# A change to a kernel

A Trainium2 kernel in Tile for eight cores. Each change is traced through the code before it is run; then its result is given, and at the end why.

## The inputs

From the reference program:

~~~python
D_MODEL = 1024
BATCH = 1
SEQ = 1024
DEPTH = 1
PLE_DIM = 256
D_MIX = D_MODEL
GDN_HEADS = 4
GDN_DK = 128
GDN_DV = 128
GDN_QK_W = GDN_HEADS * GDN_DK
GDN_V_W = GDN_HEADS * GDN_DV
GDN_CONV = 4
GDN_CHUNK = 64
CONF_CH = D_MIX - GDN_V_W
CONF_WIDTH = 31
N_GROUPS = 8
EXPERTS_PER_GROUP = 8
N_EXPERTS = N_GROUPS * EXPERTS_PER_GROUP
TOP_K = 2
D_EXPERT = 256
MOE_BLOCK = 128
EPS = 1e-6
IN_COLS = 2 * GDN_QK_W + 2 * GDN_V_W + 2 * GDN_HEADS + 2 * CONF_CH
kernel_name = 'hybrid_gdn_conformer_hmoe_block'
_drawn_inputs = setup_float32
def setup_float32(seed: int = 0) -> dict:
    key = jax.random.key(0)
    ks = jax.random.split(key, 24)
    f32 = jnp.float32
    def nrm(k, shape, scale):
        return jax.random.normal(k, shape, f32) * scale
    def gain(k, shape):
        return 1.0 + 0.05 * jax.random.normal(k, shape, f32)
    dt = jnp.exp(jax.random.uniform(ks[5], (DEPTH, GDN_HEADS), f32, np.log(1e-3), np.log(1e-1)))
    return {
        'x': nrm(ks[0], (BATCH, SEQ, D_MODEL), 1.0),
        'p': nrm(ks[1], (DEPTH, BATCH, SEQ, PLE_DIM), 1.0),
        'g_mix': gain(ks[2], (DEPTH, D_MODEL)),
        'w_in': nrm(ks[3], (DEPTH, D_MODEL, IN_COLS), D_MODEL ** -0.5),
        'w_conv_qkv': nrm(ks[4], (DEPTH, GDN_CONV, 2 * GDN_QK_W + GDN_V_W), GDN_CONV ** -0.5),
        'a_log': jnp.log(jax.random.uniform(ks[6], (DEPTH, GDN_HEADS), f32, 1.0, 16.0)),
        'dt_bias': dt + jnp.log(-jnp.expm1(-dt)),
        'g_gdn_out': gain(ks[7], (DEPTH, GDN_DV)),
        'b_glu': nrm(ks[8], (DEPTH, 2 * CONF_CH), 0.02),
        'w_conv_dw': nrm(ks[9], (DEPTH, CONF_WIDTH, CONF_CH), CONF_WIDTH ** -0.5),
        'b_conv_dw': nrm(ks[10], (DEPTH, CONF_CH), 0.02),
        'ln_conv_g': gain(ks[11], (DEPTH, CONF_CH)),
        'ln_conv_b': nrm(ks[12], (DEPTH, CONF_CH), 0.02),
        'w_out': nrm(ks[13], (DEPTH, D_MIX, D_MODEL), D_MIX ** -0.5),
        'g_moe': gain(ks[14], (DEPTH, D_MODEL)),
        'w_group_router': nrm(ks[15], (DEPTH, D_MODEL, N_GROUPS), D_MODEL ** -0.5),
        'w_expert_router': nrm(ks[16], (DEPTH, D_MODEL, N_EXPERTS), D_MODEL ** -0.5),
        'w_up': nrm(ks[17], (DEPTH, N_EXPERTS, D_MODEL, 2 * D_EXPERT), D_MODEL ** -0.5),
        'w_down': nrm(ks[18], (DEPTH, N_EXPERTS, D_EXPERT, D_MODEL), D_EXPERT ** -0.5),
        'g_ple': gain(ks[19], (DEPTH, D_MODEL)),
        'w_ple_gate': nrm(ks[20], (DEPTH, D_MODEL, D_MODEL), D_MODEL ** -0.5),
        'w_ple_proj': nrm(ks[21], (DEPTH, PLE_DIM, D_MODEL), PLE_DIM ** -0.5),
        'g_final': gain(ks[22], (D_MODEL,)),
    }
def setup_float32(seed=0):
    import zlib
    import numpy as np
    out = dict(_drawn_inputs(seed))
    spreads = {}
    factors = {'b_glu': 3.714, 'ln_conv_b': 4.496, 'g_ple': 6.908}
    for name, (base, spread) in spreads.items():
        noise = np.random.default_rng([zlib.crc32(name.encode()), seed]).standard_normal(out[name].shape)
        drawn = base * np.exp(spread * noise) if base else spread * noise
        out[name] = __import__('jax').numpy.asarray(drawn.astype(out[name].dtype))
    for name, factor in factors.items():
        out[name] = (out[name] * factor).astype(out[name].dtype)
    return out
def setup_inputs():
    return {k: jnp.asarray(v).astype(jnp.bfloat16) for k, v in setup_float32(0).items()}
~~~

## The kernel

This version passes the check below. Parts that the changes do not touch are left out, as marked.

~~~python
import math
import concourse.bass as bass
from concourse import mybir
from concourse.masks import make_identity
from concourse.libnrt import PhysicalAddress, get_dma_mask_from_physical, logical_to_physical_core_id
A = mybir.AluOpType
F = mybir.ActivationFunctionType
X = mybir.AxisListType
f32 = mybir.dt.float32
bf = mybir.dt.bfloat16
u32 = mybir.dt.uint32
ALL = [list(range(8))]
EPS = 1e-6
CAP = 16
def input_shard_spec():
    h4 = ("core_a", "core_b")
    return {
        "w_conv_dw": (None, None, h4),
        "b_conv_dw": (None, h4),
    }
def kernel(tc, ins, outs):
    nc = tc.nc
    out = outs[0]
    V, S, G, T = nc.vector, nc.scalar, nc.gpsimd, nc.tensor
# ... lines 25 to 34 left out
    with P0c as P0, PSc as PS:
        def ps(tag="ps"):
            return PS.tile([128, 512], f32, name=tag, tag=tag, bufs=5 if tag == "ps" else 3)
        def psb(tag="ps"):
            return PS.tile([128, 1024], bf, name=tag + "b", tag=tag, bufs=5 if tag == "ps" else 3)
        def a2a(o, i, pat="R P S F -> S P R F", rep=False):
            with tc.collective(replica_groups=ALL, shared_outs=[o], sems=1) as cc:
                (recv,) = cc.sems
                if rep:
                    inc = cc.remote_dma_broadcast_einops(o, i, remote_sem=recv, repeat=pat)
                else:
                    inc = cc.remote_dma_broadcast_einops(o, i, remote_sem=recv, rearrange=pat)
                cc.wait_inc(recv, inc, acquire=[o])
        t = lambda n, s, d=bf: P0.tile(s, d, name=n)
        wpp = t("wpp", [128, 2, 1024])
# ... lines 50 to 53 left out
        po = t("po", [128, 256])
        mixc = t("mixc", [128, 8, 64])
        mixg = t("mixg", [128, 8, 64])
        ident = t("ident", [128, 128])
        vT = t("vT", [128, 24], f32)
# ... lines 59 to 69 left out
        pph = t("pph", [128, 1024])
        P1c = tc.sbuf_pool(name="p1", bufs=1)
        P1 = P1c.__enter__()
        q1 = lambda n, s, d=bf: P1.tile(s, d, name=n)
        f2 = lambda n: P1.tile([128, 512], f32, name=n, tag="f2", bufs=4)
        PEc = tc.sbuf_pool(name="pe", bufs=1, side="right")
        PE_ = PEc.__enter__()
        qe = lambda n, s, d=bf: PE_.tile(s, d, name=n)
        wo = q1("wo", [128, 8, 1024])
        xm = PE_.tile([128, 4, 1024], bf, name="xm", tag="xmdw")
        xh = qe("xh", [32, 1024])
        wi = qe("wi", [128, 6, 8, 128])
# ... lines 82 to 93 left out
        def ldw(b):
            nc.sync.dma_start(out=wi[:, b, :, :], in_=wik[:, :, bass.ds(hd * 128 + cols[b], 128)])
        S.dma_start(out=vA[0:8, :], in_=ins["g_mix"][0].rearrange("(k p) -> k p", p=128))
        for i in range(4):
            nc.sync.dma_start(out=xm[:, i, :], in_=x[bass.ds(j * 512 + 128 * i, 128), :])
        S.dma_start(out=wba[:], in_=wik[:, :, 2048:2056])
        S.dma_start(out=al4[:], in_=ins["a_log"][:, :].broadcast_to([128, 4]))
        S.dma_start(out=dt4[:], in_=ins["dt_bias"][:, :].broadcast_to([128, 4]))
# ... lines 102 to 128 left out
        def ldu(e):
            nc.sync.dma_start(out=wu[:, e], in_=wup[bass.ds(pid * 64 + 8 * e, 8)].rearrange("k p c -> p k c"))
        def sel(o, pat, op, base, cm, fill=0.0):
            G.affine_select(o, o, pattern=pat, compare_op=op, fill=fill, base=base, channel_multiplier=cm)
# ... lines 133 to 143 left out
        onef = q1("onef", [128, 128], f32)
# ... lines 145 to 148 left out
        jcol = q1("jcol", [128, 1], f32)
# ... lines 150 to 153 left out
        pv = psb("pf")
        T.transpose(pv[:, 0:8], vA[0:8, :], ident[0:8, 0:8])
        V.tensor_copy(gA[:, 0:8], pv[:, 0:8])
        n1 = qe("n1", [128, 8, 544])
        jk_ = lambda: P1.tile([128, 1024], bf, name="junk", tag="f2", bufs=4)
        def tr_x(src, P, c0, w):
            pt = psb()
            for k in range(8):
                T.transpose(pt[:, k * 128 : k * 128 + w], src[:, k * 128 : k * 128 + 128], ident[0:P, 0:P])
            V.tensor_tensor(
                n1[:, :, c0 : c0 + w],
                pt[:].rearrange("p (k t) -> p k t", k=8)[:, :, 0:w],
                gA[:, 0:8].unsqueeze(2).broadcast_to([128, 8, w]),
                A.mult,
            )
# ... lines 169 to 173 left out
        pba = ps("pf")
# ... lines 175 to 187 left out
        R = qe("R", [128, 544], f32)
        pR = ps("pf")
        for i in range(4):
            T.matmul(pR[:, 128 * i : 128 * i + 128], lhsT=onef[:], rhs=dR[:, i, :], start=True, stop=True)
        pRh = ps("pf")
        T.matmul(pRh[:, 0:32], lhsT=onef[0:32, :], rhs=dRh[:], start=True, stop=True)
        S.activation(R[:, 32:544], pR[:], F.Copy)
        S.activation(R[:, 0:32], pRh[:, 0:32], F.Copy)
        tri = q1("tri", [128, 128], f32)
        G.memset(tri[:], 1.0)
        t3 = tri[:].rearrange("p (b c) -> p b c", b=2)
        sel(t3, [[64, 2], [1, 64]], A.is_ge, 0, -1)
        sel(t3, [[-64, 2], [0, 64]], A.is_ge, 0, 1)
        kst = q1("kst", [128, 128], f32)
        G.memset(kst[:], 1.0)
        sel(kst[:], [[-1, 128]], A.is_gt, 0, 1)
        neg = q1("neg", [128, 128])
# ... lines 205 to 208 left out
        sbd = q1("sbd", [128, 128], f32)
        G.memset(sbd[:], 1.0)
        s3 = sbd[:].rearrange("p (b c) -> p b c", b=2)
        sel(s3, [[-64, 2], [-1, 64]], A.is_gt, 0, 1)
        sel(s3, [[64, 2], [0, 64]], A.is_ge, 63, -1)
        hsel = q1("hsel", [128, 2, 128], f32)
        G.memset(hsel[:], 0.0)
        G.memset(hsel[0:64, 0, :], 1.0)
        G.memset(hsel[64:128, 1, :], 1.0)
        lm = q1("lm", [128, 6, 128])
        G.memset(lm[:], 0.0)
        for li in range(6):
# ... lines 221 to 242 left out
        eg = sc[:, 24:40]
        sk, br2, sq, ngc = sc[:, 40:44], sc[:, 44:48], sc[:, 48:52], sc[:, 52:56]
        gt_ = f2("gt")
        gt = gt_[:].rearrange("p (i c) -> p i c", i=4)
        Dm = q1("Dm", [128, 512], f32)
        Dm3 = Dm[:].rearrange("p (i c) -> p i c", i=4)
        LT = q1("LT", [128, 4, 128])
# ... lines 250 to 254 left out
        vk = q1("vk", [128, 4, 256])
        kd = q1("kd", [128, 2, 4, 128])
# ... lines 257 to 259 left out
        bcv, ggo, bu, bgh = vB2[:, 0:1], vB2[:, 1:2], vB2[:, 2:3], vB2[:, 3:4]
# ... lines 261 to 263 left out
        fz = lambda n: P1.tile([128, 512], f32, name=n, tag="fz", bufs=3)
        wu = t("wu", [128, 8, 8, 512])
        wd = [None]
        def ldu(e):
            nc.sync.dma_start(out=wu[:, e], in_=wup[bass.ds(pid * 64 + 8 * e, 8)].rearrange("k p c -> p k c"))
        def ldd(e):
            nc.sync.dma_start(out=wd[0][:, e], in_=wdn[bass.ds(pid * 16 + 2 * e, 2)].rearrange("k p c -> p k c"))
        def ldue(es, src):
            for e in es:
                G.tensor_copy(wu[0:1, e, 0, 0:1], src)
            for e in es:
                ldu(e)
# ... lines 276 to 280 left out
        AT = q1("AT", [128, 2, 4, 128])
# ... lines 282 to 287 left out
        zs = q1("zs", [128, 512])
# ... lines 289 to 298 left out
        with tc.manual_schedule(engines={mybir.EngineType.PE, mybir.EngineType.DVE, mybir.EngineType.Activation}):
            class Fill:
                def __init__(self, items):
                    self.items, self.pos = items, 0
                def take(self, n):
                    while self.pos < len(self.items):
                        kind, fn = self.items[self.pos]
                        if kind and n <= 0:
                            return
                        n -= kind
                        fn()
                        self.pos += 1
            def mm8(b, hf, tile):
                c = slice(272 * hf, 272 * hf + 272)
                def one(k):
                    if k == 0:
                        tile[0] = ps("pf" if b else "ps")
                    T.matmul(tile[0][:, 0:272], lhsT=wi[:, b, k, :], rhs=n1[:, k, c], start=(k == 0), stop=(k == 7))
                return [(1, lambda k=k: one(k)) for k in range(8)]
            def rawev(b, hf, tile):
                c = slice(272 * hf, 272 * hf + 272)
                return lambda: V.tensor_tensor(raw[:, b, c], tile[0][:, 0:272], R[:, c], A.mult)
            pcs = {}
            def conv4m(b, i):
                if i == 0:
                    pcs[b] = ps("pf" if b else "ps")
                db = [1, 0, 2][b]
                T.matmul(pcs[b][:], lhsT=dq[:, 3 * i + db, :], rhs=raw[:, b, 29 + i : 29 + i + 512], start=(i == 0), stop=(i == 3))
            ths = {}
            def conv4t(b):
                ths[b] = f2("th")
                S.activation(ths[b][:], pcs[b][:], F.Tanh, scale=0.5)
            def conv4v(b):
                dst = vt[:] if b == 2 else kq[:, b, :]
                V.scalar_tensor_tensor(dst, ths[b][:], 1.0, pcs[b][:], A.add, A.mult)
            pvq = psb("pf")
# ... lines 335 to 358 left out
            for kind, fn in mm8(0, 0, tk[0]):
                fn()
            S.activation(bet, bet, F.Tanh, scale=0.5)
            for i in range(4):
                V.tensor_scalar(gt[:, i, :], tri[:], g[:, i : i + 1], None, A.mult)
            rawev(0, 0, tk[0])()
            tv = [[None], [None]]
            FL1 = Fill(mm8(2, 1, tv[1]) + mm8(2, 0, tv[0]))
            FL1.take(3)
# ... lines 368 to 372 left out
            for i in range(4):
                T.matmul(pD[:, 128 * i : 128 * i + 128], lhsT=kst[:], rhs=gt[:, i, :], start=True, stop=False)
                T.matmul(pD[:, 128 * i : 128 * i + 128], lhsT=ident[:], rhs=neg[:], start=False, stop=True)
            conv4v(0)
            S.activation(Dm[:], pD[:], F.Exp)
            k2 = P1.tile([128, 512], bf, name="k2", tag="kq2")
            V.tensor_tensor(k2[:], kT, kT, A.mult)
# ... lines 380 to 382 left out
            ptk = psb("pf")
            for i in range(4):
                T.transpose(ptk[:, 128 * i : 128 * i + 128], kT[:, 128 * i : 128 * i + 128], ident[:])
            k4 = ptk[:, 0:512].rearrange("p (i c) -> p i c", i=4)
            pk = ps()
            for i in range(4):
                T.matmul(pk[:, i : i + 1], lhsT=k2[:, 128 * i : 128 * i + 128], rhs=ones[:, 0:1], start=True, stop=True)
            pg = ps()
            T.matmul(pg[:, 0:4], lhsT=tri[:], rhs=g, start=True, stop=True)
            T.matmul(pg[:, 4:8], lhsT=sbd[:], rhs=g, start=True, stop=True)
            T.matmul(pg[:, 8:12], lhsT=hsel[:, 0, :], rhs=g, start=True, stop=True)
            T.matmul(pg[:, 12:16], lhsT=hsel[:, 1, :], rhs=g, start=True, stop=True)
            S.activation(eg, pg[:, 0:16], F.Exp)
# ... lines 396 to 400 left out
            for gp in range(2):
# ... lines 402 to 408 left out
                FL1.take(5 if gp else 4)
                pt0[gp] = psb()
                for i in (2 * gp, 2 * gp + 1):
                    T.transpose(pt0[gp][:, 128 * (i % 2) : 128 * (i % 2) + 128], Um[:, i, :], ident[:])
                S.activation(Tm[:, r].rearrange("p i c -> p (i c)"), pt0[gp][:, 0:256], F.Copy)
            for li in range(2, 6):
                G.tensor_tensor(Mb[:, li], LT[:], lm[:, li, :].unsqueeze(1).broadcast_to([128, 4, 128]), A.mult)
            G.tensor_tensor(dg[:], ident[:].unsqueeze(1).broadcast_to([128, 8, 128]), eg[:, 8:16].unsqueeze(2).broadcast_to([128, 8, 128]), A.mult)
            dE = P1.tile([128, 4, 128], bf, name="dE", tag="kq2")
            G.tensor_tensor(dE[:], ident[:].unsqueeze(1).broadcast_to([128, 4, 128]), eg[:, 0:4].unsqueeze(2).broadcast_to([128, 4, 128]), A.mult)
            V.tensor_scalar(ngc, eg[:, 0:4], -1.0, None, A.mult)
            FL1.take(99)
            rawev(2, 1, tv[1])()
            rawev(2, 0, tv[0])()
            tq_ = [[None], [None]]
            q0_ = mm8(1, 0, tq_[0])
            FL2 = Fill(mm8(1, 1, tq_[1]) + q0_[:2] + [(0, rawev(1, 1, tq_[1]))] + q0_[2:])
            def vkk(i):
                S.activation(vk[:, i, 128:256], k4[:, i, :], F.Copy, scale=ngc[:, i : i + 1])
            def vkv(i):
                S.activation(vk[:, i, 0:128], ptv[:, 128 * i : 128 * i + 128], F.Copy, scale=sq[:, i : i + 1])
            def kd1(i):
                S.activation(kd[64:128, 1, i, :], k4[64:128, i, :], F.Copy, scale=eg[64:128, 4 + i : 5 + i])
            for li in range(1, 6):
                pPs, pTs, pXs = {}, {}, {}
                for gp in range(2):
                    r = slice(2 * gp, 2 * gp + 2)
                    pPs[gp] = ps()
                    for ii in range(2):
                        i = 2 * gp + ii
                        T.matmul(pPs[gp][:, 128 * ii : 128 * ii + 128], lhsT=Mb[:, li, i, :], rhs=Tm[:, i, :], start=True, stop=True)
                    S.activation(nP[:, r, :].rearrange("p i c -> p (i c)"), pPs[gp][:, 0:256], F.Copy, scale=-1.0)
                if li in (3, 4, 5):
                    FL2.take(1 if li < 5 else 2)
                if li < 5:
                    for gp in range(2):
                        pTs[gp] = ps()
# ... lines 446 to 460 left out
                if li == 1:
                    conv4m(2, 0)
                    conv4m(2, 1)
                    vkk(0)
                    vkk(1)
                    V.tensor_tensor(kd[0:64, 0], k4[0:64], eg[0:64, 4:8].unsqueeze(2).broadcast_to([64, 4, 128]), A.mult)
                if li == 2:
                    conv4m(2, 2)
                    conv4m(2, 3)
                    vkk(2)
                    conv4t(2)
                    vkk(3)
                    conv4v(2)
                if li == 3:
                    FL2.take(3)
                    kd1(0)
                    kd1(1)
                    pvb = psb("pf")
                    T.transpose(pvb[:, 0:28], vB[0:28, :], ident[0:28, 0:28])
                    T.transpose(pvb[:, 64:96], vC[:], ident[0:32, 0:32])
# ... lines 481 to 485 left out
                if li == 4:
                    ptv = psb("pf")
                    for i in range(4):
                        T.transpose(ptv[:, 128 * i : 128 * i + 128], vt[:, 128 * i : 128 * i + 128], ident[:])
                    FL2.take(2)
                    kd1(2)
                    kd1(3)
                    vkv(0)
                if li == 5:
                    vkv(1)
                    vkv(2)
                    vkv(3)
            dwu = PE_.tile([128, 4096], bf, name="dwu", tag="xmdw")
            dw2 = dwu[:, 0:2048].rearrange("p (b g c) -> p b g c", b=2, g=16)
            u2 = dwu[:, 2048:3136].rearrange("p (b t) -> p b t", b=2)
            for hf in range(2):
# ... lines 502 to 506 left out
                )
            G.memset(u2[64:128, :, 543:544], 0.0)
            tg = {}
            def gev(hf):
                c = slice(272 * hf, 272 * hf + 272)
                tg[hf] = fz("tg")
                V.tensor_tensor(tg[hf][:, 0:272], tgt[hf][0][:, 0:272], R[:, c], A.mult)
                S.activation(tg[hf][:, 0:272], tg[hf][:, 0:272], F.Tanh, scale=0.5, bias=bgh)
            def uev(hf):
                c = slice(272 * hf, 272 * hf + 272)
                tu = fz("tu")
                V.tensor_tensor(tu[:, 0:272], tut[hf][0][:, 0:272], R[:, c], A.mult)
                S.activation(tu[:, 0:272], tu[:, 0:272], F.Identity, bias=bu)
                V.scalar_tensor_tensor(u[:, c], tg[hf][:, 0:272], 1.0, tu[:, 0:272], A.add, A.mult)
            tgt, tut = [[None], [None]], [[None], [None]]
            g1, u1, g0, u0 = mm8(4, 1, tgt[1]), mm8(3, 1, tut[1]), mm8(4, 0, tgt[0]), mm8(3, 0, tut[0])
            FL3 = Fill(
                g1 + u1[:3] + [(0, lambda: gev(1))] + u1[3:] + g0[:3] + [(0, lambda: uev(1))] + g0[3:]
                + u0[:3] + [(0, lambda: gev(0))] + u0[3:]
            )
            def mk_uw(gp):
                for i in (2 * gp, 2 * gp + 1):
                    pU = ps()
                    T.matmul(pU[:, 0:256], lhsT=Um[:, i, :], rhs=vk[:, i, :], start=True, stop=True)
                    if i % 2:
                        S.activation(uw[:, i, :], pU[:, 0:256], F.Copy, scale=br2[:, i : i + 1])
                    else:
                        V.tensor_scalar(uw[:, i, :], pU[:, 0:256], br2[:, i : i + 1], None, A.mult)
            def mk_AT(gp):
                for h in range(2):
                    pA = ps()
                    T.matmul(pA[:, 0:256], lhsT=ident[:], rhs=dg[:, 4 * h + 2 * gp : 4 * h + 2 * gp + 2, :], start=True, stop=False, skip_group_check=True)
                    for m in range(2):
                        i = 2 * gp + m
                        T.matmul(pA[:, 128 * m : 128 * m + 128], lhsT=uw[:, i, 128:256], rhs=kd[:, h, i, :], start=False, stop=(m == 1), skip_group_check=True)
                    dst = AT[:, h, 2 * gp : 2 * gp + 2, :].rearrange("p i c -> p (i c)")
                    if h:
                        V.tensor_copy(dst, pA[:, 0:256])
                    else:
                        S.activation(dst, pA[:, 0:256], F.Copy)
            pcv = ps("pf")
            def taps(lo, hi):
                for g_ in range(lo, hi):
                    for b in range(2):
                        T.matmul(pcv[64 * b : 64 * b + 64, :], lhsT=dw2[:, b, g_, :], rhs=u2[:, b, 2 + 2 * g_ : 514 + 2 * g_], start=(g_ == 0), stop=(g_ == 15), tile_position=(0, 64 * b))
            pks = {}
            def kdm(n):
                i, h = n // 2, n % 2
                pks[n] = ps()
                T.matmul(pks[n][:, 0:128], lhsT=kd[:, h, i, :], rhs=uw[:, i, 0:128], start=True, stop=(n == 0))
            def xfm(n):
                i, h = n // 2, n % 2
                pX1 = ps()
                T.matmul(pX1[:, 0:128], lhsT=AT[:, h, i, :], rhs=Xf[:, n, :], start=True, stop=True)
                S.activation(Xf[:, n + 1, :], pX1[:, 0:128], F.Copy)
            mk_uw(0)
            FL2.take(3)
            mk_uw(1)
            FL2.take(99)
            rawev(1, 0, tq_[0])()
# ... lines 567 to 569 left out
            FL3.take(2)
            mk_AT(1)
            kdm(1)
            for i in range(4):
                conv4m(1, i)
            conv4t(1)
            conv4v(1)
            q2 = P1.tile([128, 512], bf, name="q2", tag="kq2")
            for n in range(1, 8):
# ... lines 579 to 585 left out
                    pE = ps("pf")
                    T.matmul(pE[:], lhsT=ones[:], rhs=dE[:].rearrange("p i c -> p (i c)"), start=True, stop=True)
                    G.tensor_tensor(q2[:], qT, qT, A.mult)
                    pGq = ps("pf")
# ... lines 590 to 594 left out
                    pQ = ps("pf")
# ... lines 596 to 598 left out
                else:
                    FL3.take(3)
# ... lines 601 to 604 left out
            for n in range(8):
                T.matmul(pY[:, 64 * n : 64 * n + 64], lhsT=Xf[:, n, :], rhs=Qe[:, 64 * n : 64 * n + 64], start=True, stop=True)
            S.activation(Yt[:], pY[:], F.Copy)
            FL3.take(99)
            pz = ps("pf")
            for k in range(8):
                T.matmul(pz[:], lhsT=wi[:, 5, k, :], rhs=n1[:, k, 32:544], start=(k == 0), stop=(k == 7))
            zr = fz("zr")
            V.tensor_tensor(zr[:], pz[:], R[:, 32:544], A.mult)
            tz = fz("tz")
            uev(0)
            V.tensor_scalar(u[:, 0:32], u[:, 0:32], jcol[:], None, A.mult)
            S.activation(tz[:], zr[:], F.Tanh, scale=0.5)
            pl_ = S.preload_act_table_set("natural_log_exp_and_others")
# ... lines 619 to 623 left out
            pM = ps()
            T.matmul(pM[:], lhsT=e128[:], rhs=q2[:], start=True, stop=False)
            V.tensor_scalar(Sin[:], Sall[:, bass.ds(vsl, 1), :].rearrange("p a b -> p (a b)"), jcol[:], None, A.mult)
            for b in range(2):
                V.tensor_copy(u2[0:64, b, 2:544], u[64 * b : 64 * b + 64, 2:544])
                V.tensor_copy(u2[64:128, b, 2:543], u[64 * b : 64 * b + 64, 3:544])
            V.scalar_tensor_tensor(zs[:], tz[:], 1.0, zr[:], A.add, A.mult)
            T.matmul(po_[:], lhsT=Sin[:], rhs=Yt[:], start=False, stop=True, skip_group_check=True)
            S.activation(o2[:], po_[:], F.Square)
            V.scalar_tensor_tensor(oz[:], po_[:], ggo, zs[:], A.mult, A.mult)
            taps(0, 4)
            T.matmul(pM[:], lhsT=o128[:], rhs=o2[:], start=False, stop=True)
            taps(4, 16)
# ... lines 637 to 641 left out
            inc1 = cc.remote_dma_broadcast_einops(mixg[:], yg[:], remote_sem=cc.sems[2], rearrange="R P S F -> S P R F")
# ... lines 643 to 649 left out
            pS = ps("pf")
# ... lines 651 to 655 left out
            lt_ = P1.tile([128, 512], f32, name="lt", tag="fz", bufs=3)
# ... lines 657 to 664 left out
            V.tensor_scalar(dl, ident[:], v1, None, A.mult)
            cnb_ = P1.tile([128, 512], f32, name="cnb", tag="fz", bufs=3)
            cnb = cnb_[:].rearrange("p (i c) -> p i c", i=4)
            pS2 = ps("pf")
            T.matmul(pS2[:, 0:128], lhsT=onef[:], rhs=dl, start=True, stop=True)
            cn_ = P1.tile([128, 512], f32, name="cn", tag="fz", bufs=3)
            cn = cn_[:].rearrange("p (i c) -> p i c", i=4)
            V.tensor_tensor(cn, mc.rearrange("p (h c) -> p h c", h=4), mu.unsqueeze(1).broadcast_to([128, 4, 128]), A.subtract)
            for h in range(4):
                V.tensor_scalar(cn[:, h, :], cn[:, h, :], vT[:, 16 + h : 17 + h], None, A.mult)
            V.tensor_tensor(cn, cn, pS2[:, 0:128].unsqueeze(1).broadcast_to([128, 4, 128]), A.mult)
            tl_ = P1.tile([128, 512], f32, name="tl", tag="f2", bufs=4)
# ... lines 677 to 684 left out
        PEc.__exit__(None, None, None)
        PWc = tc.sbuf_pool(name="pw", bufs=1, side="right", reuse_waits="tile")
        PW = PWc.__enter__()
        wd[0] = PW.tile([128, 8, 2, 1024], bf, name="wd")
# ... lines 689 to 692 left out
        pT = q1("pT", [128, 2, 128])
        ptp = psb()
        for k in range(2):
            T.transpose(ptp[:, 128 * k : 128 * k + 128], po[:, 128 * k : 128 * k + 128], ident[:])
        if True:
            V.tensor_copy(pT[:].rearrange("p a b -> p (a b)"), ptp[:, 0:256])
        for n in range(2):
            pz2 = ps()
            for k in range(2):
                T.matmul(pz2[:], lhsT=pT[:, k, :], rhs=wpp[:, k, 512 * n : 512 * n + 512], start=(k == 0), stop=(k == 1))
            if True:
                S.activation(pph[:, 512 * n : 512 * n + 512], pz2[:], F.Copy, scale=0.5)
        phs = [ps("pf"), ps("pf")]
# ... lines 706 to 714 left out
        with tc.sbuf_pool(name="p2", bufs=1, reuse_waits="tile") as P2:
            q2_ = lambda n, s, d=bf: P2.tile(s, d, name=n)
            st = q2_("st", [128, 24], f32)
            jk = q2_("jk", [128, 512])
            hb = P2.tile([128, 1024], bf, name="hb", tag="hb")
            hT = P2.tile([128, 8, 128], bf, name="hT", tag="hT")
            def tr_h(src, dst, gv):
                for hf in range(2):
                    pt = psb()
                    for kk in range(4):
                        k = 4 * hf + kk
                        T.transpose(pt[:, 128 * kk : 128 * kk + 128], src[:, 128 * k : 128 * k + 128], ident[:])
                    if hf:
                        V.tensor_tensor(dst[:, 4:8, :], pt[:, 0:512].rearrange("p (k t) -> p k t", k=4), gv[:, 4:8].unsqueeze(2).broadcast_to([128, 4, 128]), A.mult)
                    else:
                        for k in range(4):
                            S.activation(dst[:, k, :], pt[:, 128 * k : 128 * k + 128], F.Copy, scale=gv[:, k : k + 1])
            rst_ = st[:, 2:3]
            xr = P2.tile([128, 1024], bf, name="xr", tag="xrof")
# ... lines 734 to 743 left out
            O = q2_("O", [128, 4, 8, 2, 16])
            def build_O(q):
                src = ps_[:].rearrange("p (c i) -> p c i", c=8)[:, :, 2 * q : 2 * q + 2]
                for ii in range(2):
                    r = V.tensor_tensor(O[:, q, :, ii, :], src[:, :, ii].unsqueeze(2).broadcast_to([128, 8, 16]), iob[:].unsqueeze(1).broadcast_to([128, 8, 16]), A.is_equal)
                return r
# ... lines 750 to 764 left out
            pwm = ps()
            for _ in range(8):
                T.matmul(pwm[:], lhsT=hb[:, 0:128], rhs=hb[:, 0:512], start=True, stop=True)
            S.activation(xr[:], hs[:], F.Copy, scale=rst_)
            G.tensor_tensor(xr[:], xr[:], gmr[:], A.mult)
# ... lines 770 to 789 left out
            with tc.collective(replica_groups=ALL, shared_outs=[r[:] for r in Xr], sems=4) as cc:
                incs = []
                for q in range(4):
                    Xs = P2.tile([128, 8, 8, 32], bf, name="Xs%d" % q, tag="xs", bufs=4)
# ... lines 794 to 816 left out
            pc2 = [ps("pf"), ps("pf")]
            Yps, Yrs, acts = {}, {}, {}
            def up(e):
                xq, io = Xr[e // 2], (e % 2) * 16
                pu = ps()
                for m in (0, 1, 2, 3):
                    for k in range(8):
                        T.matmul(pu[:, 128 * m : 128 * m + 128], lhsT=wu[:, e, k, 128 * m : 128 * m + 128], rhs=xq[:, :, k, io : io + 16], start=(k == 0), stop=(k == 7))
                ta = P2.tile([128, 256], f32, name="ta", tag="ta", bufs=2)
                S.activation(ta[:], pu[:, 0:256], F.Tanh, scale=0.5)
                V.scalar_tensor_tensor(ta[:], ta[:], 1.0, pu[:, 0:256], A.add, A.mult)
                act = P2.tile([128, 2, 128], bf, name="act", tag="act", bufs=2)
                V.tensor_tensor(act[:].rearrange("p a b -> p (a b)"), ta[:], pu[:, 256:512], A.mult)
                acts[e] = act
            def down(e):
                pc, ee = divmod(e, 2)
                if ee == 0:
                    Yps[pc] = P2.tile([128, 2, 1024], bf, name="Yp", tag="xs", bufs=4)
                    Yrs[pc] = P2.tile([128, 2, 1024], bf, name="Yr", tag="yr", bufs=3)
# ... lines 836 to 855 left out
            def comb(pc):
                for n in range(2):
                    for ee in range(2):
                        e = 2 * pc + ee
                        T.matmul(pc2[n][:], lhsT=Gm[:, e, :], rhs=Yrs[pc][:, ee, 512 * n : 512 * n + 512], start=(e == 0), stop=(e == 7))
            def overflow():
                nmax = nc.values_load(cmi[0:1, 0:1], min_val=0, max_val=256)
                with tc.If(nmax > CAP):
                    wuF = [P2.tile([128, 4, 512], bf, name="wuF%d" % a, tag="xs", bufs=4) for a in range(2)]
                    wdF = P2.tile([128, 2, 1024], bf, name="wdF", tag="xs", bufs=4)
                    wx = P2.tile([128, 2048], bf, name="wx", tag="xs", bufs=4)
                    xT = wx[:, 0:1024].rearrange("p (k t) -> p k t", k=8)
                    aF = wx[:, 1024:1280].rearrange("p (k t) -> p k t", k=2)
                    tF = P2.tile([128, 256], f32, name="tF", tag="ta", bufs=2)
                    fo = P2.tile([128, 256], f32, name="fo", tag="ta", bufs=2)
# ... lines 871 to 913 left out
            def gates():
                pct = ps("pf")
# ... lines 916 to 933 left out
                OG = P2.tile([128, 8, 8, 16], bf, name="OG", tag="hb2")
# ... lines 935 to 945 left out
            pwm2 = ps("pf")
# ... lines 947 to 963 left out
            hb2 = P2.tile([128, 1024], bf, name="hb2", tag="hb2")
            hT2 = P2.tile([128, 8, 128], bf, name="hT2", tag="hT")
# ... lines 966 to 975 left out
            pwm3 = ps("pf")
# ... lines 977 to 982 left out
            tq = P2.tile([128, 1024], bf, name="tq", tag="hb")
# ... lines 984 to 996 left out
            of = P2.tile([128, 1024], bf, name="of", tag="xrof")
            oa = [P2.tile([128, 8, 256], bf, name="oa%d" % n, tag="xs", bufs=4) for n in range(4)]
# ... lines 999 to 1023 left out
~~~

## The check

Each version is built for the chip and then run in the instruction-level simulator with its race detector on. The run must end, and the outputs must be finite and agree with the reference within bounds. A version can fail by a data race, a semaphore race, a deadlock, NaN or inf, wrong values, a read of memory that it has not written, or a refusal by the build. The simulator fills memory that was never written with NaN and refuses most reads of bytes that still belong to an earlier tile. Tile gives a tile its slot at its first write; tiles of one tag take their slots in the order in which the code first writes them, while other ready work may be reordered; a deadlock over slots is found when the kernel is built. The race detector takes semaphore waits and drains, with what follows from them, as order. Queue order serves between TensorE's matmuls and transposes, except in the row-tile case below; on another engine it does not order a compute instruction's write after an earlier compute instruction's read, whatever the distance. It also counts as data races, when nothing orders them, two engines on one PSUM bank and 32-partition quadrant, reads included; two matmuls from different row tiles of one tiling mode into one bank and quadrant; and two Pool instructions in which different Q7 cores both read or both write the same 16 partitions, the cores being counted from each operand's start partition. A wait on an engine's compute instruction covers its earlier compute instructions. Most reads of SBUF or PSUM bytes last written under another tensor's name are refused, padding included.

## Change 1, to the kernel above

~~~diff
--- before.py
+++ after.py
@@ -193,12 +193,12 @@
         T.matmul(pRh[:, 0:32], lhsT=onef[0:32, :], rhs=dRh[:], start=True, stop=True)
         S.activation(R[:, 32:544], pR[:], F.Copy)
         S.activation(R[:, 0:32], pRh[:, 0:32], F.Copy)
-        tri = q1("tri", [128, 128], f32)
+        tri = q1("tri", [128, 128])
         G.memset(tri[:], 1.0)
         t3 = tri[:].rearrange("p (b c) -> p b c", b=2)
         sel(t3, [[64, 2], [1, 64]], A.is_ge, 0, -1)
         sel(t3, [[-64, 2], [0, 64]], A.is_ge, 0, 1)
-        kst = q1("kst", [128, 128], f32)
+        kst = q1("kst", [128, 128])
         G.memset(kst[:], 1.0)
         sel(kst[:], [[-1, 128]], A.is_gt, 0, 1)
         neg = q1("neg", [128, 128])
@@ -206,12 +206,12 @@
         n3 = neg[:].rearrange("p (b c) -> p b c", b=2)
         sel(n3, [[64, 2], [1, 64]], A.is_ge, 0, -1, fill=-30000.0)
         sel(n3, [[-64, 2], [0, 64]], A.is_ge, 0, 1, fill=-30000.0)
-        sbd = q1("sbd", [128, 128], f32)
+        sbd = q1("sbd", [128, 128])
         G.memset(sbd[:], 1.0)
         s3 = sbd[:].rearrange("p (b c) -> p b c", b=2)
         sel(s3, [[-64, 2], [-1, 64]], A.is_gt, 0, 1)
         sel(s3, [[64, 2], [0, 64]], A.is_ge, 63, -1)
-        hsel = q1("hsel", [128, 2, 128], f32)
+        hsel = q1("hsel", [128, 2, 128])
         G.memset(hsel[:], 0.0)
         G.memset(hsel[0:64, 0, :], 1.0)
         G.memset(hsel[64:128, 1, :], 1.0)
@@ -242,8 +242,9 @@
         bet, y, ay, g = sc[:, 0:4], sc[:, 4:8], sc[:, 8:12], sc[:, 12:16]
         eg = sc[:, 24:40]
         sk, br2, sq, ngc = sc[:, 40:44], sc[:, 44:48], sc[:, 48:52], sc[:, 52:56]
-        gt_ = f2("gt")
-        gt = gt_[:].rearrange("p (i c) -> p i c", i=4)
+        gt = P1.tile([128, 2, 4, 128], bf, name="gt", tag="f2", bufs=4)
+        gb = q1("gb", [128, 2, 4])
+        gl = q1("gl", [128, 4], f32)
         Dm = q1("Dm", [128, 512], f32)
         Dm3 = Dm[:].rearrange("p (i c) -> p i c", i=4)
         LT = q1("LT", [128, 4, 128])
@@ -359,22 +360,77 @@
             for kind, fn in mm8(0, 0, tk[0]):
                 fn()
             S.activation(bet, bet, F.Tanh, scale=0.5)
+            V.tensor_copy(gb[:, 0], g)
+            V.tensor_tensor(gl[:], g, gb[:, 0], A.subtract)
+            V.tensor_copy(gb[:, 1], gl[:])
+            rawev(0, 0, tk[0])()
             for i in range(4):
-                V.tensor_scalar(gt[:, i, :], tri[:], g[:, i : i + 1], None, A.mult)
-            rawev(0, 0, tk[0])()
-            tv = [[None], [None]]
-            FL1 = Fill(mm8(2, 1, tv[1]) + mm8(2, 0, tv[0]))
-            FL1.take(3)
+                V.tensor_scalar(gt[:, 0, i, :], tri[:], g[:, i : i + 1], None, A.mult)
+                V.tensor_scalar(gt[:, 1, i, :], tri[:], gl[:, i : i + 1], None, A.mult)
+            tv, tq_, tz_ = [[None], [None]], [[None], [None]], [None]
+            tgt, tut = [[None], [None]], [[None], [None]]
+            pg = ps()
+            for a in range(2):
+                for x_, mk in enumerate((tri[:], sbd[:], hsel[:, 0, :], hsel[:, 1, :])):
+                    T.matmul(pg[:, 4 * x_ : 4 * x_ + 4], lhsT=mk, rhs=gb[:, a], start=(a == 0 and x_ == 0), stop=(a == 1 and x_ == 3), skip_group_check=True)
+            S.activation(eg, pg[:, 0:16], F.Exp)
+            def z_one(k):
+                if k == 0:
+                    tz_[0] = ps("pf")
+                T.matmul(tz_[0][:], lhsT=wi[:, 5, k, :], rhs=n1[:, k, 32:544], start=(k == 0), stop=(k == 7))
+            tg = {}
+            def zev():
+                zr = fz("zr")
+                V.tensor_tensor(zr[:], tz_[0][:], R[:, 32:544], A.mult)
+                tz = fz("tz")
+                S.activation(tz[:], zr[:], F.Tanh, scale=0.5)
+                V.scalar_tensor_tensor(zs[:], tz[:], 1.0, zr[:], A.add, A.mult)
+            def gev(hf):
+                c = slice(272 * hf, 272 * hf + 272)
+                tg[hf] = fz("tg")
+                V.tensor_tensor(tg[hf][:, 0:272], tgt[hf][0][:, 0:272], R[:, c], A.mult)
+                S.activation(tg[hf][:, 0:272], tg[hf][:, 0:272], F.Tanh, scale=0.5, bias=bgh)
+            def uev(hf):
+                c = slice(272 * hf, 272 * hf + 272)
+                tu = fz("tu")
+                V.tensor_tensor(tu[:, 0:272], tut[hf][0][:, 0:272], R[:, c], A.mult)
+                S.activation(tu[:, 0:272], tu[:, 0:272], F.Identity, bias=bu)
+                V.scalar_tensor_tensor(u[:, c], tg[hf][:, 0:272], 1.0, tu[:, 0:272], A.add, A.mult)
+            grp = [
+                (mm8(2, 1, tv[1]), rawev(2, 1, tv[1])),
+                (mm8(2, 0, tv[0]), rawev(2, 0, tv[0])),
+                (mm8(1, 1, tq_[1]), rawev(1, 1, tq_[1])),
+                (mm8(1, 0, tq_[0]), rawev(1, 0, tq_[0])),
+                ([(1, lambda k=k: z_one(k)) for k in range(8)], zev),
+                (mm8(4, 1, tgt[1]), lambda: gev(1)),
+                (mm8(3, 1, tut[1]), lambda: uev(1)),
+                (mm8(4, 0, tgt[0]), lambda: gev(0)),
+                (mm8(3, 0, tut[0]), None),
+            ]
+            items, ev = [], None
+            for mms, fn in grp:
+                items += mms[:2] + ([(0, ev)] if ev else []) + mms[2:]
+                ev = fn
+            FL = Fill(items)
+            FL.take(2)
             for i in range(4):
                 conv4m(0, i)
             conv4t(0)
             V.tensor_scalar(bet, bet, 0.5, 0.5, A.mult, A.add)
             pD = ps()
             for i in range(4):
-                T.matmul(pD[:, 128 * i : 128 * i + 128], lhsT=kst[:], rhs=gt[:, i, :], start=True, stop=False)
+                T.matmul(pD[:, 128 * i : 128 * i + 128], lhsT=kst[:], rhs=gt[:, 0, i, :], start=True, stop=False)
+                T.matmul(pD[:, 128 * i : 128 * i + 128], lhsT=kst[:], rhs=gt[:, 1, i, :], start=False, stop=False)
                 T.matmul(pD[:, 128 * i : 128 * i + 128], lhsT=ident[:], rhs=neg[:], start=False, stop=True)
+            FL.take(3)
             conv4v(0)
             S.activation(Dm[:], pD[:], F.Exp)
+            def vkk(i):
+                S.activation(vk[:, i, 128:256], k4[:, i, :], F.Copy, scale=ngc[:, i : i + 1])
+            def vkv(i):
+                S.activation(vk[:, i, 0:128], ptv[:, 128 * i : 128 * i + 128], F.Copy, scale=sq[:, i : i + 1])
+            def kd1(i):
+                S.activation(kd[64:128, 1, i, :], k4[64:128, i, :], F.Copy, scale=eg[64:128, 4 + i : 5 + i])
             k2 = P1.tile([128, 512], bf, name="k2", tag="kq2")
             V.tensor_tensor(k2[:], kT, kT, A.mult)
             pG = ps()
@@ -384,15 +440,14 @@
             for i in range(4):
                 T.transpose(ptk[:, 128 * i : 128 * i + 128], kT[:, 128 * i : 128 * i + 128], ident[:])
             k4 = ptk[:, 0:512].rearrange("p (i c) -> p i c", i=4)
+            V.tensor_scalar(ngc, eg[:, 0:4], -1.0, None, A.mult)
+            for i in range(4):
+                vkk(i)
+            kd1(0)
+            kd1(1)
             pk = ps()
             for i in range(4):
                 T.matmul(pk[:, i : i + 1], lhsT=k2[:, 128 * i : 128 * i + 128], rhs=ones[:, 0:1], start=True, stop=True)
-            pg = ps()
-            T.matmul(pg[:, 0:4], lhsT=tri[:], rhs=g, start=True, stop=True)
-            T.matmul(pg[:, 4:8], lhsT=sbd[:], rhs=g, start=True, stop=True)
-            T.matmul(pg[:, 8:12], lhsT=hsel[:, 0, :], rhs=g, start=True, stop=True)
-            T.matmul(pg[:, 12:16], lhsT=hsel[:, 1, :], rhs=g, start=True, stop=True)
-            S.activation(eg, pg[:, 0:16], F.Exp)
             V.tensor_scalar(sk, pk[:, 0:4], 4 * EPS, None, A.add)
             V.reciprocal(br2, sk)
             V.tensor_tensor(br2, br2, bet, A.mult)
@@ -406,29 +461,20 @@
                 V.tensor_tensor(Mb[:, 0, r], LT[:, r], lmb(0), A.mult)
                 V.tensor_tensor(Um[:, r], ident[:].unsqueeze(1).broadcast_to([128, 2, 128]), Mb[:, 0, r], A.subtract)
                 V.tensor_tensor(Mb[:, 1, r], LT[:, r], lmb(1), A.mult)
-                FL1.take(5 if gp else 4)
+                FL.take(5 if gp else 9)
                 pt0[gp] = psb()
                 for i in (2 * gp, 2 * gp + 1):
                     T.transpose(pt0[gp][:, 128 * (i % 2) : 128 * (i % 2) + 128], Um[:, i, :], ident[:])
                 S.activation(Tm[:, r].rearrange("p i c -> p (i c)"), pt0[gp][:, 0:256], F.Copy)
+                kd1(2 + gp)
             for li in range(2, 6):
                 G.tensor_tensor(Mb[:, li], LT[:], lm[:, li, :].unsqueeze(1).broadcast_to([128, 4, 128]), A.mult)
             G.tensor_tensor(dg[:], ident[:].unsqueeze(1).broadcast_to([128, 8, 128]), eg[:, 8:16].unsqueeze(2).broadcast_to([128, 8, 128]), A.mult)
             dE = P1.tile([128, 4, 128], bf, name="dE", tag="kq2")
             G.tensor_tensor(dE[:], ident[:].unsqueeze(1).broadcast_to([128, 4, 128]), eg[:, 0:4].unsqueeze(2).broadcast_to([128, 4, 128]), A.mult)
-            V.tensor_scalar(ngc, eg[:, 0:4], -1.0, None, A.mult)
-            FL1.take(99)
-            rawev(2, 1, tv[1])()
-            rawev(2, 0, tv[0])()
-            tq_ = [[None], [None]]
-            q0_ = mm8(1, 0, tq_[0])
-            FL2 = Fill(mm8(1, 1, tq_[1]) + q0_[:2] + [(0, rawev(1, 1, tq_[1]))] + q0_[2:])
-            def vkk(i):
-                S.activation(vk[:, i, 128:256], k4[:, i, :], F.Copy, scale=ngc[:, i : i + 1])
-            def vkv(i):
-                S.activation(vk[:, i, 0:128], ptv[:, 128 * i : 128 * i + 128], F.Copy, scale=sq[:, i : i + 1])
-            def kd1(i):
-                S.activation(kd[64:128, 1, i, :], k4[64:128, i, :], F.Copy, scale=eg[64:128, 4 + i : 5 + i])
+            V.tensor_tensor(kd[0:64, 0], k4[0:64], eg[0:64, 4:8].unsqueeze(2).broadcast_to([64, 4, 128]), A.mult)
+            FA = [0, 0, 1, 1, 1, 2]
+            FB = [0, 0, 1, 3, 3, 4]
             for li in range(1, 6):
                 pPs, pTs, pXs = {}, {}, {}
                 for gp in range(2):
@@ -438,8 +484,7 @@
                         i = 2 * gp + ii
                         T.matmul(pPs[gp][:, 128 * ii : 128 * ii + 128], lhsT=Mb[:, li, i, :], rhs=Tm[:, i, :], start=True, stop=True)
                     S.activation(nP[:, r, :].rearrange("p i c -> p (i c)"), pPs[gp][:, 0:256], F.Copy, scale=-1.0)
-                if li in (3, 4, 5):
-                    FL2.take(1 if li < 5 else 2)
+                FL.take(FA[li])
                 if li < 5:
                     for gp in range(2):
                         pTs[gp] = ps()
@@ -461,20 +506,13 @@
                 if li == 1:
                     conv4m(2, 0)
                     conv4m(2, 1)
-                    vkk(0)
-                    vkk(1)
-                    V.tensor_tensor(kd[0:64, 0], k4[0:64], eg[0:64, 4:8].unsqueeze(2).broadcast_to([64, 4, 128]), A.mult)
                 if li == 2:
                     conv4m(2, 2)
                     conv4m(2, 3)
-                    vkk(2)
                     conv4t(2)
-                    vkk(3)
                     conv4v(2)
                 if li == 3:
-                    FL2.take(3)
-                    kd1(0)
-                    kd1(1)
+                    FL.take(FB[li])
                     pvb = psb("pf")
                     T.transpose(pvb[:, 0:28], vB[0:28, :], ident[0:28, 0:28])
                     T.transpose(pvb[:, 64:96], vC[:], ident[0:32, 0:32])
@@ -487,11 +525,10 @@
                     ptv = psb("pf")
                     for i in range(4):
                         T.transpose(ptv[:, 128 * i : 128 * i + 128], vt[:, 128 * i : 128 * i + 128], ident[:])
-                    FL2.take(2)
-                    kd1(2)
-                    kd1(3)
+                    FL.take(FB[li])
                     vkv(0)
                 if li == 5:
+                    FL.take(FB[li])
                     vkv(1)
                     vkv(2)
                     vkv(3)
@@ -506,24 +543,6 @@
                     A.mult,
                 )
             G.memset(u2[64:128, :, 543:544], 0.0)
-            tg = {}
-            def gev(hf):
-                c = slice(272 * hf, 272 * hf + 272)
-                tg[hf] = fz("tg")
-                V.tensor_tensor(tg[hf][:, 0:272], tgt[hf][0][:, 0:272], R[:, c], A.mult)
-                S.activation(tg[hf][:, 0:272], tg[hf][:, 0:272], F.Tanh, scale=0.5, bias=bgh)
-            def uev(hf):
-                c = slice(272 * hf, 272 * hf + 272)
-                tu = fz("tu")
-                V.tensor_tensor(tu[:, 0:272], tut[hf][0][:, 0:272], R[:, c], A.mult)
-                S.activation(tu[:, 0:272], tu[:, 0:272], F.Identity, bias=bu)
-                V.scalar_tensor_tensor(u[:, c], tg[hf][:, 0:272], 1.0, tu[:, 0:272], A.add, A.mult)
-            tgt, tut = [[None], [None]], [[None], [None]]
-            g1, u1, g0, u0 = mm8(4, 1, tgt[1]), mm8(3, 1, tut[1]), mm8(4, 0, tgt[0]), mm8(3, 0, tut[0])
-            FL3 = Fill(
-                g1 + u1[:3] + [(0, lambda: gev(1))] + u1[3:] + g0[:3] + [(0, lambda: uev(1))] + g0[3:]
-                + u0[:3] + [(0, lambda: gev(0))] + u0[3:]
-            )
             def mk_uw(gp):
                 for i in (2 * gp, 2 * gp + 1):
                     pU = ps()
@@ -560,18 +579,16 @@
                 T.matmul(pX1[:, 0:128], lhsT=AT[:, h, i, :], rhs=Xf[:, n, :], start=True, stop=True)
                 S.activation(Xf[:, n + 1, :], pX1[:, 0:128], F.Copy)
             mk_uw(0)
-            FL2.take(3)
             mk_uw(1)
-            FL2.take(99)
-            rawev(1, 0, tq_[0])()
+            for i in range(4):
+                conv4m(1, i)
             kdm(0)
             S.activation(Xp[:, 1, :], pks[0][:, 0:128], F.Copy)
             mk_AT(0)
-            FL3.take(2)
+            FL.take(3)
             mk_AT(1)
             kdm(1)
-            for i in range(4):
-                conv4m(1, i)
+            FL.take(2)
             conv4t(1)
             conv4v(1)
             q2 = P1.tile([128, 512], bf, name="q2", tag="kq2")
@@ -597,7 +614,7 @@
                         T.matmul(pQ[:, 128 * i : 128 * i + 128], lhsT=uw[:, i, 128:256], rhs=qkT[:, i, :], start=True, stop=True)
                     V.tensor_tensor(Qe[:], Qd[:], pQ[:], A.add)
                 else:
-                    FL3.take(3)
+                    FL.take(3)
             inc0 = cc.remote_dma_broadcast_einops(Sall[:], Xp[:, 8, :], remote_sem=cc.sems[0], repeat="R P F -> S P R F")
             cc.wait_inc(cc.sems[0], inc0, acquire=[Sall[:]])
             ldue([2], Sall[0:1, 0, 0:1])
@@ -605,17 +622,6 @@
             for n in range(8):
                 T.matmul(pY[:, 64 * n : 64 * n + 64], lhsT=Xf[:, n, :], rhs=Qe[:, 64 * n : 64 * n + 64], start=True, stop=True)
             S.activation(Yt[:], pY[:], F.Copy)
-            FL3.take(99)
-            pz = ps("pf")
-            for k in range(8):
-                T.matmul(pz[:], lhsT=wi[:, 5, k, :], rhs=n1[:, k, 32:544], start=(k == 0), stop=(k == 7))
-            zr = fz("zr")
-            V.tensor_tensor(zr[:], pz[:], R[:, 32:544], A.mult)
-            tz = fz("tz")
-            uev(0)
-            V.tensor_scalar(u[:, 0:32], u[:, 0:32], jcol[:], None, A.mult)
-            S.activation(tz[:], zr[:], F.Tanh, scale=0.5)
-            pl_ = S.preload_act_table_set("natural_log_exp_and_others")
             po_ = ps()
             for i in range(4):
                 T.matmul(po_[:, 128 * i : 128 * i + 128], lhsT=uw[:, i, 0:128], rhs=qkT[:, i, :], start=(i == 0), stop=False, skip_group_check=True)
@@ -623,22 +629,26 @@
                 T.matmul(po_[:, 64 * n : 64 * n + 64], lhsT=Xp[:, n, :], rhs=Qe[:, 64 * n : 64 * n + 64], start=False, stop=False, skip_group_check=True)
             pM = ps()
             T.matmul(pM[:], lhsT=e128[:], rhs=q2[:], start=True, stop=False)
+            pl_ = S.preload_act_table_set("natural_log_exp_and_others")
+            FL.take(12)
             V.tensor_scalar(Sin[:], Sall[:, bass.ds(vsl, 1), :].rearrange("p a b -> p (a b)"), jcol[:], None, A.mult)
-            for b in range(2):
-                V.tensor_copy(u2[0:64, b, 2:544], u[64 * b : 64 * b + 64, 2:544])
-                V.tensor_copy(u2[64:128, b, 2:543], u[64 * b : 64 * b + 64, 3:544])
-            V.scalar_tensor_tensor(zs[:], tz[:], 1.0, zr[:], A.add, A.mult)
             T.matmul(po_[:], lhsT=Sin[:], rhs=Yt[:], start=False, stop=True, skip_group_check=True)
             S.activation(o2[:], po_[:], F.Square)
             V.scalar_tensor_tensor(oz[:], po_[:], ggo, zs[:], A.mult, A.mult)
-            taps(0, 4)
+            FL.take(5)
             T.matmul(pM[:], lhsT=o128[:], rhs=o2[:], start=False, stop=True)
-            taps(4, 16)
+            FL.take(99)
             fr = f2("fr")
             S.activation(fr[:], pM[:], F.Ln, bias=eps2c[:])
             S.activation(frb[:], fr[:], F.Exp, scale=-0.5)
             yg = q1("yg", [128, 8, 64])
             V.tensor_tensor(yg[:].rearrange("p a b -> p (a b)"), oz[:], frb[:], A.mult)
+            uev(0)
+            V.tensor_scalar(u[:, 0:32], u[:, 0:32], jcol[:], None, A.mult)
+            for b in range(2):
+                V.tensor_copy(u2[0:64, b, 2:544], u[64 * b : 64 * b + 64, 2:544])
+                V.tensor_copy(u2[64:128, b, 2:543], u[64 * b : 64 * b + 64, 3:544])
+            taps(0, 16)
             inc1 = cc.remote_dma_broadcast_einops(mixg[:], yg[:], remote_sem=cc.sems[2], rearrange="R P S F -> S P R F")
             S.activation(cT[:].rearrange("p a b -> p (a b)"), pcv[:], F.Identity, bias=bcv, scale=0.5)
             inc2 = cc.remote_dma_broadcast_einops(mixc[:], cT[:], remote_sem=cc.sems[1], rearrange="R P S F -> S P R F")
@@ -662,17 +672,16 @@
             V.tensor_scalar(v1, v1, 0.0, EPS, A.max, A.add)
             G.tensor_tensor(v1, v1, mhalf[:, 0:1], A.pow)
             dl = lt_[:, 256:384]
-            V.tensor_scalar(dl, ident[:], v1, None, A.mult)
             cnb_ = P1.tile([128, 512], f32, name="cnb", tag="fz", bufs=3)
             cnb = cnb_[:].rearrange("p (i c) -> p i c", i=4)
-            pS2 = ps("pf")
-            T.matmul(pS2[:, 0:128], lhsT=onef[:], rhs=dl, start=True, stop=True)
             cn_ = P1.tile([128, 512], f32, name="cn", tag="fz", bufs=3)
             cn = cn_[:].rearrange("p (i c) -> p i c", i=4)
             V.tensor_tensor(cn, mc.rearrange("p (h c) -> p h c", h=4), mu.unsqueeze(1).broadcast_to([128, 4, 128]), A.subtract)
+            V.tensor_scalar(dl, ident[:], v1, None, A.mult)
+            pS2 = ps("pf")
+            T.matmul(pS2[:, 0:128], lhsT=onef[:], rhs=dl, start=True, stop=True)
             for h in range(4):
-                V.tensor_scalar(cn[:, h, :], cn[:, h, :], vT[:, 16 + h : 17 + h], None, A.mult)
-            V.tensor_tensor(cn, cn, pS2[:, 0:128].unsqueeze(1).broadcast_to([128, 4, 128]), A.mult)
+                V.scalar_tensor_tensor(cn[:, h, :], cn[:, h, :], vT[:, 16 + h : 17 + h], pS2[:, 0:128], A.mult, A.mult)
             tl_ = P1.tile([128, 512], f32, name="tl", tag="f2", bufs=4)
             tl = tl_[:].rearrange("p (i c) -> p i c", i=4)
             yc = q1("yc", [128, 4, 128])
@@ -690,18 +699,6 @@
         G.tensor_copy(wu[0:1, 3:5, 0, 0:1], mixg[0:1, 0:2, 0:1])
         for l, e in ((ldd, 0), (ldd, 1), (ldd, 2), (ldu, 3), (ldd, 3), (ldu, 4)):
             l(e)
-        pT = q1("pT", [128, 2, 128])
-        ptp = psb()
-        for k in range(2):
-            T.transpose(ptp[:, 128 * k : 128 * k + 128], po[:, 128 * k : 128 * k + 128], ident[:])
-        if True:
-            V.tensor_copy(pT[:].rearrange("p a b -> p (a b)"), ptp[:, 0:256])
-        for n in range(2):
-            pz2 = ps()
-            for k in range(2):
-                T.matmul(pz2[:], lhsT=pT[:, k, :], rhs=wpp[:, k, 512 * n : 512 * n + 512], start=(k == 0), stop=(k == 1))
-            if True:
-                S.activation(pph[:, 512 * n : 512 * n + 512], pz2[:], F.Copy, scale=0.5)
         phs = [ps("pf"), ps("pf")]
         for n in range(2):
             T.matmul(phs[n][:], lhsT=ident[:], rhs=xo[:, 512 * n : 512 * n + 512], start=True, stop=False)
@@ -762,10 +759,21 @@
             pl = ps()
             for k in range(8):
                 T.matmul(pl[:, 0:72], lhsT=hT[:, k, :], rhs=wr[:, k, :], start=(k == 0), stop=(k == 7))
+            pT = q2_("pT", [128, 2, 128])
+            ptp = psb("pf")
+            for k in range(2):
+                T.transpose(ptp[:, 128 * k : 128 * k + 128], po[:, 128 * k : 128 * k + 128], ident[:])
+            S.activation(pT[:].rearrange("p a b -> p (a b)"), ptp[:, 0:256], F.Copy)
             pwm = ps()
-            for _ in range(8):
+            for _ in range(4):
                 T.matmul(pwm[:], lhsT=hb[:, 0:128], rhs=hb[:, 0:512], start=True, stop=True)
+            pz2 = [ps("pf"), ps("pf")]
+            for n in range(2):
+                for k in range(2):
+                    T.matmul(pz2[n][:], lhsT=pT[:, k, :], rhs=wpp[:, k, 512 * n : 512 * n + 512], start=(k == 0), stop=(k == 1))
             S.activation(xr[:], hs[:], F.Copy, scale=rst_)
+            for n in range(2):
+                S.activation(pph[:, 512 * n : 512 * n + 512], pz2[n][:], F.Copy, scale=0.5)
             G.tensor_tensor(xr[:], xr[:], gmr[:], A.mult)
             pp2 = ps()
             with tc.high_priority():
~~~

### Trace

1. The diff, hunk by hunk.
- `tri`, `kst`, `sbd`, `hsel`: f32 becomes bf16 in P1.
- `gt`: f32 [128,512] becomes bf16 [128,2,4,128] on tag `f2`; new `gb` (bf16) and `gl` (f32).
- `g` is split into high and low parts. `pg` (tag `ps`) moves ahead of `pD` and becomes one eight-matmul group. FL1, FL2, FL3 and the z product become one `FL` of 72 matmuls on `pf`. `pD` gains a matmul per i.
- `ngc`, `vkk`, `kd1` and the `kd[0:64, 0]` write move up beside `ptk`. Takes use `FA` and `FB`.
- `conv4m(1, i)` moves before `kdm(0)`; old definitions go.
- z and `zs` leave the tail; the table preload is followed by `FL.take(12)`, then 5, then 99. `uev(0)`, the `u2` copies and `taps` follow `yg`.
- `cn`: two multiplies become a `scalar_tensor_tensor` with `pS2`.
- `pT`, `ptp`, `pz2` move into P2, tags `pf`; four warm-up matmuls go.

2. Masks and split. The masks hold 0 and 1, exact in bf16; Pool memsets and selects already run on bf16 `neg`. `gt[:, 0]` rounds g exactly as `gb[:, 0]` does, and `gt[:, 1]` rounds `gl = g - gb[:, 0]`. The pair carries about 16 significant bits, so the exponent sums barely move. Matmul operands are bf16 on both sides in every printed use. `gt` takes 2·4·128·2 = 2048 bytes, the size of an `f2` slot.

3. Does `pg` with one start lose partial sums? At `a=0, x_=0` the start clears the bits of the whole bank over four quadrants and writes columns 0..3. Columns 4..15 then find clear bits and overwrite; at `a=1` all four ranges find set bits and add. The Trainium skill states exactly this rule for one `first_mm` per bank with disjoint columns. Stop is on the last, and `S.activation(eg, pg[:, 0:16], F.Exp)` follows. In `pD`, each i closes before the next start, so clearing an older finished group's bits loses nothing.

4. Fill counting. Matmuls 1-8 are (2,1), 9-16 (2,0), 17-24 (1,1), 25-32 (1,0), 33-40 z, 41-48 (4,1), 49-56 (3,1), 57-64 (4,0), 65-72 (3,0). Each evacuation sits after the second matmul of the next group, and `take` runs a zero-kind item even at n=0.
- Takes 2, 3, 9, 5 reach 2, 5, 14, 19. `rawev(2,1)` comes after 10, `rawev(2,0)` after 18, both before `conv4m(2, 0)` at li=1.
- li=2 reaches 20; li=3, 1+3, reaches 24; li=4, 1+3, reaches 28 with `rawev(1,1)` after 26; li=5, 2+4, reaches 34.
- After 34 the next item is `rawev(1,0)`, kind 0, so it runs at once. Hence `conv4m(1, i)` after `mk_uw(1)` has both halves of `raw`.

5. Can the three `pf` slots lock up under the manual order?
- `tv[1]`, `ptk`, `tv[0]` fill all three at matmul 9. Matmul 17 needs a slot: `rawev(2,1)` was placed after 10 and frees `tv[1]`.
- `ptk` is last read by the `kd[0:64, 0]` multiply, before li=1, where `pcs[2]` needs a slot. Live then are `tq_[1]` and `pcs[2]`; `conv4v(2)` frees the latter.
- li=4: matmul 25 opens `tq_[0]` beside `tq_[1]`; `ptv` then needs the slot of `pvb`, whose readers are partly left out. The old counts settle it: old FL2 took 1+3, 1+2, 2, opening its second tile at li=5 with `tq_[1]` and `ptv` still live. So `pvb` had to be released by instructions placed before that, and only the li=3 lines after its transposes offer room. That release precedes `ptv` here too.
- li=5: matmul 33 opens z beside `tq_[0]` and `ptv`, with `tq_[1]` freed after 26. Three slots suffice.
- `pcs[1]` then joins z only, `rawev(1,0)` and `vkv(3)` having freed two. `pcv` takes its slot at the late `taps`.

6. The n loop. Takes 3 and 2 reach 39. The first `FL.take(3)` gives 40-42 and then `zev`; the next gives 43-45, and so on. Unfinished work usually holds one slot, leaving two for `pE`, `pGq`, `pQ`. Their consumers and branch conditions are partly left out, but the old loop likewise carried one unfinished filler tile there.

7. `fz` has three slots. `zev` uses `zr` and `tz` and finishes both in its own `zs` write. `gev(1)` holds `tg[1]` until `uev(1)` after 58; `gev(0)` follows after 66, `uev(0)` after `take(99)`. At most two are live, plus the next one's slot. `bgh` and `bu` come from `vB2`, filled around li=3, before matmul 50.

8. Does the preload break a later Tanh? `gev(0)` runs after 66, thus possibly after `preload_act_table_set`. By the Trainium skill a compiler pass loads the needed set before every activation, so a missing Tanh costs reloads; it would give wrong values only if that pass were bypassed. Nothing printed bypasses it.

9. `kd1` and `vkk` early: `eg` is written by Exp before, `ngc` by VectorE immediately before `vkk`. All four `kd1` calls remain: 0, 1, then `2 + gp`. ScalarE and VectorE both read the `ptk` bank, and Tile serialises a bank between engines. `vk`'s other half still comes from `vkv(0..3)` before `mk_uw`.

10. Tail. `zs` is ready well before `oz`: even without loop takes, 39+12 = 51 passes 42. `FL.take(99)` emits `gev(0)` and the last of (3,0), then `uev(0)`, the mask on `u[:, 0:32]`, the copies into `u2`, then `taps(0, 16)`; `u[:, 272:544]` came from `uev(1)`. `pM` stays open meanwhile in its own `ps` bank while filler uses `pf`.

11. `cn`: inputs are SBUF `cn`, pointer `vT`, and one PSUM tensor `pS2`, so the one-PSUM-input rule holds. The product is the same.

12. `pT` in P2 costs 512 bytes, a small growth; the total cannot be formed. `ptp`, `pz2[0]`, `pz2[1]` take `pf` slots, at most two of them live at once, since `pT` is copied from `ptp` before `pz2[0]` is written; a `phs` tile must be evacuated to `hs` earlier, in left-out lines. `po` and `wpp` live in P0. Every reader of `pph` lies in unprinted lines; an early one would be the one gap.

13. Weighing: no certain fault appears. The riskiest new access is `conv4m(1, i)` on `raw`, closed by the zero-kind `rawev(1,0)` running after matmul 34; the slot pressure at `ptv` closes by the old counts. Residual doubt lies in the moved `pph` production and the unprinted n-loop lines. The forecast is a pass.

Verdict before the run: it passes the check (chance of passing: 83 in 100).

### Result

The version passed the check.

## Why change 1 passed

A near version read memory that it had not written, or went out of bounds:

~~~text
concourse.bass_interp.WorkerFailure: Worker process crashed during simulation: 1 (exit code 1), 2 (exit code 1), 3 (exit code 1), 4 (exit code 1), 5 (exit code 1), 6 (exit code 1), 7 (exit code 1), 8 (exit code 1)
Worker 1 raised RuntimeError: Attempt to read data for sbuf tensor raw_370 (id: 61) accessed memory that's partially uninitialized
(The other workers' errors are in this exception's `raised`, and on stderr.)
~~~

From that version to this one:

~~~diff
--- before.py
+++ after.py
@@ -475,5 +475,5 @@
             V.tensor_tensor(kd[0:64, 0], k4[0:64], eg[0:64, 4:8].unsqueeze(2).broadcast_to([64, 4, 128]), A.mult)
             FA = [0, 0, 1, 1, 1, 2]
-            FB = [0, 0, 0, 3, 3, 3]
+            FB = [0, 0, 1, 3, 3, 4]
             for li in range(1, 6):
                 pPs, pTs, pXs = {}, {}, {}
~~~

The place that the near version broke is the read of `raw` by `conv4m(1, i)`. It now stands directly after `mk_uw(1)`, and the old `FL2.take(99)` with its explicit `rawev(1, 0, tq_[0])()` is gone. Only the fill counts now place that evacuation.

In `items`, `rawev(1, 0, ...)` follows the second z matmul, number 34. The takes before the li loop (2, 3, 9, 5) reach 19. The loop reaches 20 at li=2, 24 at li=3, 28 at li=4. At li=5, `FA` adds 2 and `FB` adds 4, reaching 34. `take` returns only on `if kind and n <= 0`, so the zero-kind evacuation runs in that same call. Both halves of `raw[:, 1]` are therefore written before `conv4m(1, i)`, which reads columns 29 to 543 over its four shifts.

The near version had `FB[5]` = 3 and stopped at 33, so `rawev(1, 0, ...)`, which writes columns 0 to 271, had not been issued. Its message says a read of `raw_370` was "partially uninitialized"; the reader is not named, but `conv4m(1, 0)` is the first printed read of those columns. The other changed entry, `FB[2]`, is never used: `FL.take(FB[li])` stands only under li 3, 4 and 5.

The deciding rule, that a matmul may not read an unwritten byte, comes from the check and the message; the placement comes from the code.

On a chip. No chip run of this version is shown, and a pass in the simulator leaves that open.

The trace in hindsight. The forecast was right. Step 4 decided it: its counts 19, 20, 24, 28, 34 recount correctly, and it names the zero-kind evacuation after matmul 34.

Step 5 says "only the li=3 lines after its transposes offer room". That is too narrow: the left-out lines inside the li loop also run at li=4, before `ptv`. Its slot conclusion survives. Step 10 says "`FL.take(99)` emits `gev(0)`". The printed takes give 56 plus 3 for each loop take, so four loop takes would already pass 66 and run it earlier; that count is not printed. Its "`pM` stays open meanwhile" holds only for the takes of 12 and 5: the `o128` matmul with `stop=True` closes the group before `FL.take(99)`. Step 1 puts the `kd[0:64, 0]` write "beside `ptk`"; it stands after the `dE` product, just before the li loop, as step 5 has it.

Steps 6 and 12 rested on left-out lines, as did step 7 for `vB2`. The pass settles the doubts on slots and on `pph` for the simulator.

To carry over. When evacuations become zero-cost items in a matmul fill list, add up every take before each moved reader and check that the total reaches the matmul the evacuation follows; here one matmul fewer left half of `raw[:, 1]` unwritten.
